# A change to a kernel

A Trainium2 kernel in raw Bass for eight cores. Each change is traced through the code before it is run; then its result is given, and at the end why.

## The inputs

From the reference program:

~~~python
D_MODEL = 1024
BATCH = 2
SEQ = 16384
DEPTH = 2
DEC_BATCH = 8
DEC_SEQ = 16
PAST_LEN = 1024
CHUNK = 64
WINDOW = 128
N_WIN_CHUNKS = WINDOW // CHUNK
HEAD_DIM = 64
N_Q_HEADS = 8
N_KV_HEADS = 2
GROUP = N_Q_HEADS // N_KV_HEADS
ATTN_WIDTH = N_Q_HEADS * HEAD_DIM
KV_WIDTH = N_KV_HEADS * HEAD_DIM
POOL_WINDOWS = (2, 4, 8, 16)
N_POOL_GROUPS = 4
POOL_WIDTH = 512
POOL_GROUP_DIM = POOL_WIDTH // N_POOL_GROUPS
POOL_MAXW = max(POOL_WINDOWS)
POOL_HIST = POOL_MAXW - 1
N_BRANCHES = 2
IN_WIDTH = ATTN_WIDTH + 2 * KV_WIDTH + POOL_WIDTH + N_BRANCHES * D_MODEL
D_FF = 2816
CONV_WIDTH = 3
CONV_HIST = CONV_WIDTH - 1
EPS = 1e-6
NEG_INF = -1e30
kernel_name = "hybrid_streaming_swa_pool_convffn_step"
def setup_inputs(seed: int = 0) -> dict:
    key = jax.random.key(seed)
    ks = jax.random.split(key, 24)
    def nrm(k, shape, scale):
        return jax.random.normal(k, shape, jnp.float32) * scale
    return {
        'x_prompt': nrm(ks[0], (BATCH, SEQ, D_MODEL), 1.0),
        'x_sample': nrm(ks[1], (DEC_BATCH, DEC_SEQ, D_MODEL), 1.0),
        'cache_k': nrm(ks[2], (DEPTH, DEC_BATCH, WINDOW, N_KV_HEADS, HEAD_DIM), 1.0),
        'cache_v': nrm(ks[3], (DEPTH, DEC_BATCH, WINDOW, N_KV_HEADS, HEAD_DIM), 1.0),
        'state_pool': nrm(ks[4], (DEPTH, DEC_BATCH, POOL_HIST, POOL_WIDTH), 1.0),
        'state_conv': nrm(ks[5], (DEPTH, DEC_BATCH, CONV_HIST, 2 * D_FF), 1.0),
        'norm_mix': 1.0 + nrm(ks[6], (DEPTH, D_MODEL), 0.05),
        'w_in': nrm(ks[7], (DEPTH, D_MODEL, IN_WIDTH), D_MODEL ** -0.5),
        'q_norm': 1.0 + nrm(ks[8], (DEPTH, HEAD_DIM), 0.05),
        'k_norm': 1.0 + nrm(ks[9], (DEPTH, HEAD_DIM), 0.05),
        'sinks': nrm(ks[10], (DEPTH, N_Q_HEADS), 1.0),
        'w_pool': nrm(ks[11], (DEPTH, N_POOL_GROUPS, POOL_GROUP_DIM, POOL_GROUP_DIM), POOL_GROUP_DIM ** -0.5),
        'pool_scale': 1.0 + nrm(ks[12], (DEPTH, POOL_WIDTH), 0.05),
        'w_br_attn': nrm(ks[13], (DEPTH, ATTN_WIDTH, D_MODEL), ATTN_WIDTH ** -0.5),
        'w_br_pool': nrm(ks[14], (DEPTH, POOL_WIDTH, D_MODEL), POOL_WIDTH ** -0.5),
        'gate_bias': nrm(ks[15], (DEPTH, N_BRANCHES, D_MODEL), 0.01),
        'w_out': nrm(ks[16], (DEPTH, D_MODEL, D_MODEL), D_MODEL ** -0.5),
        'norm_ffn': 1.0 + nrm(ks[17], (DEPTH, D_MODEL), 0.05),
        'w_up': nrm(ks[18], (DEPTH, D_MODEL, 2 * D_FF), D_MODEL ** -0.5),
        'conv_w': nrm(ks[19], (DEPTH, CONV_WIDTH, 2 * D_FF), CONV_WIDTH ** -0.5),
        'conv_b': nrm(ks[20], (DEPTH, 2 * D_FF), 0.01),
        'w_down': nrm(ks[21], (DEPTH, D_FF, D_MODEL), D_FF ** -0.5),
    }
~~~

## The kernel

This version passes the check below. Parts that the changes do not touch are left out, as marked.

~~~python
from contextlib import ExitStack
import numpy as np
import concourse.bass as bass
import concourse.mybir as mybir
from concourse.bass_utils import run_bass_kernel_spmd
F32 = mybir.dt.float32
BF16 = mybir.dt.bfloat16
ACTF = mybir.ActivationFunctionType
ALU = mybir.AluOpType
NCORES = 8
D = 1024
KT = 8
OWN = 4096
HALO = 384
TS = 16
TP = HALO + OWN
TT = TP + TS
EPS = 1e-6
DFF = 2816
NCH = 44
NJ = 22
PVL = 222
NXS = 4
NFG = 9
FW = 480
N0 = HALO + TS
NE = 194 + TS
MIX_UNITS = [("kv", 2048), ("q", 4096), ("pin", 4096), ("eg0", 4096), ("eg1", 4096), ("eg2", 4096), ("eg3", 4096),
             ("bra", 4096), ("brp", 4096), ("out0", 4096), ("out1", 4096)]
FFN_UNITS = [(f"up{f}", 4096) for f in range(11)] + [(f"dn{u}", 4096 if u < 5 else 2048) for u in range(6)]
UNITS = MIX_UNITS + FFN_UNITS
SIZE = dict(UNITS)
NU = len(UNITS)
UIDX = {n: i for i, (n, _) in enumerate(UNITS)}
OFF_G = [0, 8]
OFF_GB = 16
OFF_PS = 32
OFF_CW = [36, 80, 124]
OFF_CB = 168
OFF_GQ = 212
OFF_GK = 213
OFF_SK = 214
class Banks:
    def __init__(self, n=8):
        self.n = n
        self.clock = 0
        self.rel = {b: b - n for b in range(n)}
        self.busy = set()
        self.old = {}
    def get(self):
        b = min((b for b in range(self.n) if b not in self.busy), key=lambda x: self.rel[x])
        self.busy.add(b)
        return b
    def pair(self):
        c = [b for b in range(0, self.n, 2) if b not in self.busy and b + 1 not in self.busy]
        if not c:
            c = [b for b in range(self.n - 1) if b not in self.busy and b + 1 not in self.busy]
        b = min(c, key=lambda x: max(self.rel[x], self.rel[x + 1]))
        self.busy |= {b, b + 1}
        return b
    def put(self, *bs):
        for b in bs:
            self.clock += 1
            self.busy.discard(b)
            self.rel[b] = self.clock
# ... lines 66 to 75 left out
    g.l, g.i, g.k, g.own, g.last, g.par = l, 0, f"{l}m0", False, False, 0
# ... lines 77 to 87 left out
        g.l, g.i, g.k, g.own, g.last, g.par = l, i, f"{l}m{i}", True, i == 8, i % 2
# ... lines 89 to 108 left out
        g.last = i == NFG - 1
# ... lines 110 to 122 left out
class Slots:
    def __init__(self):
        self.n = 0
        self.ends = {}
    def take(self, ended_by, slot=None):
        if slot is None:
            slot = self.n % NXS
            self.n += 1
        prev = self.ends.get(slot)
        self.ends[slot] = (f"xs{slot}", ended_by) if ended_by[0] == "st" else ("dve_xn", ended_by)
        return slot, prev
def order_of_work(mg, fg, nm):
    sl = Slots()
    out = []
    add = out.append
    ncast = [0]
    def cast():
        if ncast[0] < len(CASTS):
            add(("cast", ncast[0]))
            ncast[0] += 1
    def load(J, p, slot=None):
        J.slot[p], prev = sl.take((J.k, 2 * p + 1), slot)
        add(("load", J, p, prev))
    def rload(g, p, slot=None):
        g.slot[p], prev = sl.take(("st", g.k, p), slot)
        add(("rload", g, p, prev))
    def loads(J):
        for p in range(4):
            load(J, p)
    def scales(J):
        add(("root", J))
        for p in range(4):
            add(("scale", J, p))
    def projections(G, pooled=True):
        vs = [("v", G, t) for t in list(range(len(G.tiles))) + (["s"] if G.samp else [])]
        def p(j):
            return [("pin", G, j), ("win", G, j)] if pooled else []
        def d(j):
            return [("dT", G, j)] if pooled else []
        def q(c):
            return [("qk", G, c), ("sq", G, c)]
        return [q("k") + ([] if pooled else vs), p(3) + q(0) + [("rms", G, "k")], p(2) + q(1) + [("rms", G, 0)], p(1) + q(2) + [("rms", G, 1)] + d(3),
                q(3) + [("rms", G, 2)] + p(0), (vs[:2] if pooled else []) + [("rms", G, 3)] + (vs[2:] if pooled else []), d(2) + d(1) + d(0)
                + ([("pins", G)] if G.samp else []) + [("state", G)]]
    def att(G):
        n = len(G.att)
        steps = [[] for _ in range(2 * n + 1)]
        for a in range(n):
            steps[2 * a].append(("S", G, a))
            steps[2 * a + 1].append(("PV", G, a))
            steps[2 * a + 2].insert(0, ("T", G, a))
        return steps
    def att_close(*Gs):
        A = [(G, a) for G in Gs for a in range(len(G.att))]
        steps = []
        for i in range(len(A) + 2):
            steps.append(([("T",) + A[i - 2]] if 0 <= i - 2 < len(A) else []) + ([("PV",) + A[i - 1]] if 0 <= i - 1 < len(A) else [])
                         + ([("S",) + A[i]] if i < len(A) else []))
        return steps
    def att_wide(*Gs):
        A = [(G, a) for G in Gs for a in range(len(G.att))]
        steps = [[] for _ in range(2 * len(A) + 2)]
        for i, t in enumerate(A):
            steps[2 * i].append(("S",) + t)
            steps[2 * i + 2].insert(0, ("PV",) + t)
            steps[2 * i + 3].append(("T",) + t)
        return steps
    def mixer(l, i, steps):
        G, last = mg[l][i], i == 8
        job = nm[l, "f", 0] if last else nm[l, "m", i + 2] if 1 <= i <= 6 else None
        steps = list(steps)
        if last:
            for n in ("up0", "up1", "up2"):
                add(("wload", l, n))
        if job is not None:
            loads(job)
        for m in range(KT):
            add(("E", G, m))
            if steps:
                out.extend(steps.pop(0))
            if m in (1, 3, 5) and 1 <= i <= 7:
                cast()
            if job is not None:
                if 1 <= m <= 4:
                    add(("stat", job, m - 1))
                if m == 5:
                    add(("fold2", job))
                if m == 6:
                    add(("fold3", job))
            if last and m in (1, 3, 5):
                add(("wload", l, f"up{(m + 5) // 2}"))
                add(("wload", l, f"up{(m + 11) // 2}"))
        if last:
            add(("wload", l, "up9"))
            add(("wload", l, "up10"))
        if job is not None:
            scales(job)
        for p in range(4):
            rload(G, p)
        add(("F", G, 0, 0))
        while steps:
            out.extend(steps.pop(0))
        add(("F", G, 0, 1))
        for c in range(4):
            add(("Fx", G, c))
        add(("F", G, 1, 0))
        for c in range(4, 8):
            add(("Fx", G, c))
    def ffn_up(l, g, mid):
        for j in range(NJ):
            add(("up", g, j, 0))
            add(("up", g, j, 1))
            if j > 0:
                add(("gelu", g, j - 1))
            mid(j)
        add(("gelu", g, NJ - 1))
        if g.last or g.samp:
            add(("cstate", g))
    def ffn_down(l, g, job):
        add(("dn", g, 0, 0, 16))
        if job is not None:
            scales(job)
        for c in range(1, 4):
            add(("dn", g, c, 0, 16))
# ... lines 247 to 256 left out
    def head():
        G0, G1, G2 = mg[0][0:3]
        n0, n1, n2 = (nm[0, "m", i] for i in range(3))
        for p in range(4):
            add(("x2k", n0, p))
        scales(n0)
        add(("xe", G0))
        for p in range(4):
            add(("x2k", n1, p))
        out.extend([("qk", G0, "k"), ("root", n1), ("sq", G0, "k"), ("scale", n1, 0)])
        out.extend([("v", G0, t) for t in (0, 1, 2, "s")])
        out.extend([("scale", n1, 1), ("scale", n1, 2), ("rms", G0, "k")])
        for p in range(4):
            load(n2, p)
        for c in range(4):
            out.extend([("qk", G0, c), ("sq", G0, c)] + ([("rms", G0, c - 1)] if c else []))
        out.extend([("scale", n1, 3), ("qk", G1, "k"), ("sq", G1, "k"), ("rms", G0, 3), ("v", G1, 0), ("v", G1, 1), ("rms", G1, "k"),
                    ("v", G1, 2), ("v", G1, 3), ("wpt", 0)])
        steps = att_wide(G0)
        def piece(*stages):
            out.extend(stages)
            if steps:
                out.extend(steps.pop(0))
        piece(("qk", G1, 0), ("sq", G1, 0))
        piece(("pin", G0, 3), ("win", G0, 3), ("pin", G0, 2), ("win", G0, 2))
        out.extend([("rms", G1, 0)])
        piece(("qk", G1, 1), ("sq", G1, 1))
        add(("dT", G0, 3))
        piece(("pin", G0, 1), ("win", G0, 1), ("pin", G0, 0), ("win", G0, 0))
        out.extend([("rms", G1, 1), ("dT", G0, 2)])
        piece(("qk", G1, 2), ("sq", G1, 2))
        add(("stat", n2, 0))
        piece(("pin", G1, 3))
        out.extend([("rms", G1, 2), ("dT", G0, 1), ("stat", n2, 1)])
        piece(("qk", G1, 3), ("sq", G1, 3))
        out.extend([("dT", G0, 0), ("stat", n2, 2)])
        piece(("pin", G1, 2))
        out.extend([("rms", G1, 3), ("stat", n2, 3), ("fold2", n2)])
        piece(("pin", G1, 1))
        add(("fold3", n2))
        scales(n2)
        for j in (3, 2, 1):
            add(("win", G1, j))
        piece(("qk", G2, "k"), ("sq", G2, "k"))
        piece(("v", G2, 0), ("v", G2, 1), ("rms", G2, "k"), ("v", G2, 2), ("v", G2, 3))
        add(("dT", G1, 3))
        out.extend([("pins", G0), ("state", G0)])
        steps += [[]] * (2 - len(steps)) + att_wide(G1)
        piece(("qk", G2, 0), ("sq", G2, 0))
        piece(("pin", G1, 0), ("win", G1, 0))
        out.extend([("rms", G2, 0), ("dT", G1, 2)])
        piece(("qk", G2, 1), ("sq", G2, 1))
        add(("dT", G1, 1))
        piece(("pin", G2, 3), ("win", G2, 3))
        add(("rms", G2, 1))
        piece(("qk", G2, 2), ("sq", G2, 2))
        add(("dT", G1, 0))
        piece(("pin", G2, 2), ("win", G2, 2))
        add(("rms", G2, 2))
        piece(("qk", G2, 3), ("sq", G2, 3))
        piece(("pin", G2, 1), ("win", G2, 1))
        add(("rms", G2, 3))
        for f in range(4):
            add(("fold", 0, f))
        out.extend([("dT", G2, 3), ("pin", G2, 0), ("win", G2, 0)])
        steps += [[]] * (3 - len(steps))
        for j in (2, 1, 0):
            steps[2 - j] = steps[2 - j] + [("dT", G2, j)]
        return steps
    def change():
        g = fg[0][8]
        G0, G1, G2 = mg[1][0:3]
        n0, n1, n2 = (nm[1, "m", i] for i in range(3))
        def mid(j):
            if j == 0:
                loads(n1)
            if 1 <= j <= 4:
                add(("stat", n1, j - 1))
            if j == 6:
                add(("fold2", n1))
            if j == 7:
                add(("fold3", n1))
            if j == 8:
                scales(n1)
            if j == 10:
                loads(n0)
            if j in (11, 13, 15, 17):
                add(("stat", n0, (j - 11) // 2))
            if j == 18:
                add(("fold2", n0))
            if j == 19:
                add(("fold3", n0))
            if j in (3, 5, 7):
                add(("wload", 1, {3: "kv", 5: "q", 7: "pin"}[j]))
            if j == 13:
                add(("exp", 1))
        ffn_up(0, g, mid)
        add(("tables", 1))
        scales(n0)
        load(n2, 0, 4)
        load(n2, 1, 5)
# ... lines 358 to 375 left out
        steps = att_close(G0, G1)
        for c in range(4, 8):
# ... lines 378 to 384 left out
            if c == 6:
                add(("fold3", n2))
                out.extend([("win", G1, 3), ("win", G1, 2), ("win", G1, 1)])
            add(("dn", g, c, 11, NJ))
        for c in range(4, 8):
            add(("dnx", g, c))
        scales(n2)
        for n in ("eg0", "brp", "bra", "eg1", "out0", "eg2", "eg3", "out1"):
            add(("wload", 1, n))
        add(("dT", G1, 3))
        *parts, rest = projections(G2)
        for p in parts:
            if p[0][0:2] == ("pin", G2):
                if p[0][2] == 3:
                    out.extend([("dT", G1, 2), ("pin", G1, 0), ("win", G1, 0)])
                if p[0][2] == 2:
                    add(("dT", G1, 1))
                if p[0][2] == 1:
                    add(("dT", G1, 0))
            out.extend(p)
            if steps:
                out.extend(steps.pop(0))
        while steps:
            out.extend(steps.pop(0))
        for f in range(4):
            add(("fold", 1, f))
        out.extend(rest)
    for l in range(2):
        begun = head() if l == 0 else []
        for i in range(9):
            steps = begun if i == 0 else att(mg[l][i + 1]) if i < 8 else []
            mixer(l, i, steps)
            if 1 <= i <= 6:
                for p in projections(mg[l][i + 2]):
                    out.extend(p)
        add(("corr", l))
        for g in fg[l]:
            if l == 0 and g.last:
                change()
                continue
            job = None if g.last else nm[l, "f", g.i + 1]
            def mid(j):
                if g.i == 0 and j % 2 == 0 and j >= 10:
                    add(("wload", l, f"dn{j // 2 - 5}"))
                if l == 0 and g.i > 0 and j in (2, 6, 10):
                    cast()
                if job is not None:
                    if j == 9:
                        loads(job)
                    if j in (11, 13, 15, 17):
                        add(("stat", job, (j - 11) // 2))
                    if j == 18:
                        add(("fold2", job))
                    if j == 20:
                        add(("fold3", job))
            ffn_up(l, g, mid)
            ffn_down(l, g, job)
    return out
CASTS = [(0, n) for n, _ in FFN_UNITS] + [(1, n) for n, _ in UNITS]
BASE = 16512
END = 229344
def build(marks, final):
    nc = bass.Bass("TRN2", target_bir_lowering=False)
    def din(name, shape, dt=F32):
        return nc.dram_tensor(name, list(shape), dt, kind="ExternalInput").ap()
    def dout(name, shape, dt=F32):
        return nc.dram_tensor(name, list(shape), dt, kind="ExternalOutput").ap()
# ... lines 452 to 456 left out
    expA_d = din("expA", [128, 8, 128])
    expB_d = din("expB", [128, 8, 128])
# ... lines 459 to 476 left out
    xm = [nc.dram_tensor(f"xm{l}", [KT, 128, TT], F32, kind="Internal").ap() for l in range(2)]
    x1 = nc.dram_tensor("x1", [KT, 128, TT], F32, kind="Internal").ap()
    wb = nc.dram_tensor("wb", [2 * NU, 128, 4096], BF16, kind="Internal").ap()
    with ExitStack() as es:
        off = {}
        def tile(name, shape, dt, at_):
            n = (int(np.prod(shape[1:])) * (4 if dt == F32 else 2) + 31) // 32 * 32
            off[name] = (at_, at_ + n)
            assert at_ + n <= END, name
            return nc.alloc_sbuf_tensor_at(name, list(shape), dt, offset=at_)
        top = [BASE]
        def sb(name, shape, dt):
            t = tile(name, shape, dt, top[0])
            top[0] = off[name][1]
            return t
# ... lines 492 to 512 left out
        def mixw(n):
            wt[n] = sb("w_" + n, [128, SIZE[n]], BF16)
# ... lines 515 to 520 left out
        expAB = [sb(f"exp{i}", [128, 8, 128], F32) for i in range(2)]
        PT = [sb(f"PT{i}", [128, 2, 1024], BF16) for i in range(2)]
        pinb = [sb(f"pinb{i}", [128, 528], F32) for i in range(3)]
        win = [sb(f"win{i}", [128, 528], F32) for i in range(2)]
# ... lines 525 to 555 left out
        dT0 = sb("dT0", [128, 4, 512], BF16)
        qT = sb("qT", [128, 4, 512], BF16)
        mixw("out1")
        mixT = sb("mixT", [128, KT, 512], BF16)
        M = off["mixT"][0]
        onesf = tile("onesf", [128, 128], F32, off["aT0"][0])
        srt = [tile(f"srt{i}", [128, 512], F32, off[f"tg0{i}"][0]) for i in range(2)]
        sq = [tile(f"sq{i}", [128, 512], BF16, off[f"tg1{i}"][0]) for i in range(2)]
        wraw = tile("wraw", [128, 512], F32, off["atok0"][0])
        xst = [tile("xst0", [128, KT, N0], F32, M + 8192 - KT * N0 * 4), tile("xst1", [128, KT, 512], F32, off["w_out0"][0])]
        mixE = tile("mixE", [128, KT, NE], BF16, M)
        xE = tile("xE", [128, KT, NE], BF16, M + 8192 - 2 * KT * NE)
        q1 = [tile("q1a", [128, 4, 512], BF16, off["w_out1"][0]), tile("q1b", [128, 4, 384], BF16, off["xE"][0] - 3072)]
        pq0 = tile("pq0", [128, 4, 16 + HALO - 190], F32, M - 4096)
        xs += [tile(f"xsl{4 + i}", [128, 2, 512], F32, off["w_eg0"][0] + 4096 * i) for i in range(2)]
        top[0] = U0
        for n, sz in FFN_UNITS[:11]:
            wt[n] = sb("w_" + n, [128, sz], BF16)
        ug = [sb(f"ug{i}", [128, FW], F32) for i in range(3)]
        uv = [sb(f"uv{i}", [128, FW], F32) for i in range(3)]
        assert early <= top[0]
        for n, sz in FFN_UNITS[11:]:
            wt[n] = sb("w_" + n, [128, sz], BF16)
        actT = sb("actT", [128, NJ, FW], BF16)
        assert top[0] <= off["q1b"][0], (top[0], off["q1b"])
        psb = es.enter_context(nc.psum_tensor("psb", [128, 8, 512], F32))
        def pvc(l, o, n=1):
            return pv[:, l * PVL + o: l * PVL + o + n]
        def wv(n, k):
            return wt[n][:, 0:SIZE[n]].rearrange("p (k c) -> p k c", k=k)
        mg = [mixer_groups(l) for l in range(2)]
        fg = [ffn_groups(l) for l in range(2)]
        xn, aT, dT = [xn0, xn1], [aT0, aT1], [dT0, dT1]
        for l in range(2):
            for g in mg[l]:
# ... lines 591 to 593 left out
                g.X = g.eX = xn[b]
                g.off = g.qo = 0
                g.eA, g.eD, g.eM, g.q = aT[b], dT[b], mixT, qT
                if g.i == 0:
                    g.off = g.qo = g.C0
                    g.eX, g.eD, g.eM, g.q = xE, dE, mixE, qE
                    g.kx, g.vx = kg0, Vg0
                else:
# ... lines 602 to 619 left out
        nm = {}
        for l in range(2):
            for g in mg[l]:
                J = nm[l, "m", g.i] = Norm()
# ... lines 624 to 626 left out
            for g in fg[l]:
                J = nm[l, "f", g.i] = Norm()
# ... lines 629 to 636 left out
        AG = order_of_work(mg, fg, nm)
        dram = {"xT": xT, "x1": x1, "xm0": xm[0], "xm1": xm[1]}
        def stored_by(src, t, n):
            if src == "xT":
                return []
            gs, segs = (mg[int(src[2])], "rsegs") if src[1] == "m" else (fg[0], "osegs")
            return [g for g in gs for (a, b, u) in (g.rsegs if segs == "rsegs" else g.osegs) if u < t + n and t < u + b - a]
        def rows(x, p, t, n):
            return x[2 * p:2 * p + 2, :, t:t + n].rearrange("k p t -> p k t")
        sems, value, bank = {}, {}, {}
        def sem(name):
            if name not in sems:
                sems[name] = es.enter_context(nc.semaphore(name))
            return sems[name]
        def up(name, key, n=1):
            value[name] = value.get(name, 0) + n
            marks[name, key] = value[name]
            return sem(name), n
        def at(name, key):
            assert not final or (name, key) in marks, (name, key)
            return sem(name), marks.get((name, key), 0)
        sq_turn = {it[1:]: i for i, it in enumerate([it for it in AG if it[0] == "sq"])}
        sq_at = list(sq_turn)
        pin_turn = {it[1:]: i for i, it in enumerate([it for it in AG if it[0] == "pin"])}
        pin_at = list(pin_turn)
        pb_at = [x for x in pin_at if x[0] is not mg[0][0]]
        pb_turn = {x: i for i, x in enumerate(pb_at)}
        def pin_tile(G, j):
            return pq0[:, j, :] if G is mg[0][0] else pinb[pb_turn[G, j] % 3]
        att_turn = {it[1:]: i for i, it in enumerate([it for it in AG if it[0] == "S"])}
        mix_turn = {it[1:]: i for i, it in enumerate([it for it in AG if it[0] == "E"])}
        mix_at = list(mix_turn)
        G0_, GL = mg[0][0], mg[0][8]
        def span_of(G, c):
            return 0 if c == "k" else G.C0
        def flat(G):
            return G.i < 3
        PB = Banks()
        def pe(e):
            def take(key, *ended):
                b = PB.get()
                bank[key] = b
                old = PB.old.get(b)
                PB.old[b] = ended
                return b, old
            def sum_squares(J, kk):
                e.wait_ge(*at("dve_x2" if J.keep == 0 and kk % 2 else "act_x2", (J.k, kk)))
                e.matmul(out=psb[:, bank["n", J.k], J.A:J.B], lhsT=onesf[:, :], rhs=sqx[kk % 3][:, J.A:J.B],
                         start=kk == 0, stop=kk == 7).then_inc(*up("pe_x2", (J.k, kk)))
            e.wait_ge(*at("dve_const", 0))
            for it in AG:
                k, G = it[0], it[1]
                if k == "x2k":
# ... lines 690 to 694 left out
                    if J.keep == 0:
                        sum_squares(J, 2 * p)
                        sum_squares(J, 2 * p + 1)
                elif k == "root" and G.keep is None:
                    b, old = take(("n", G.k), "dve_xn", (G.k, 7))
                    if old:
# ... lines 701 to 706 left out
                elif k == "qk":
# ... lines 708 to 713 left out
                    if G.first and c == 0 and G.l == 0:
                        e.wait_ge(*at("w0_q_a", 0))
                        e.wait_ge(*at("w0_q_b", 0))
                    elif G.first and c in ("k", 0):
# ... lines 718 to 720 left out
                    X, O = (G.X, 0) if c == "k" else (G.eX, G.off)
# ... lines 722 to 776 left out
                elif k == "S":
                    a = it[2]
                    col, n, q0, nkc, kp, vp, kc, vc = G.att[a]
                    if a == 0:
                        e.wait_ge(*at("dve_qk", (G.k, 3)))
                    if nkc == TS:
                        e.wait_ge(*at("kcache", G.l))
                    for X, (kx, nk) in enumerate(((kp, 128), (kc, nkc))):
# ... lines 785 to 790 left out
                        for g in range(2):
                            ins = e.matmul(out=psb[0:nk, b + g, 0:4 * n].rearrange("p (h q) -> p h q", h=4),
                                           lhsT=kx[g * 64:(g + 1) * 64, 0:nk],
                                           rhs=G.q[g * 64:(g + 1) * 64, 0:4, col - G.qo:col - G.qo + n], start=True, stop=True)
                        ins.then_inc(*up("pe_s", (G.k, a, X)))
                        PB.put(b, b + 1)
                elif k == "PV":
# ... lines 798 to 806 left out
                    if a == 0:
                        e.wait_ge(*at("dve_v", (G.k, "s" if G.samp else len(G.tiles) - 1)))
                        if G.i < 2:
                            e.wait_ge(*at("pool_ones", G.l))
# ... lines 811 to 848 left out
                elif k == "E":
# ... lines 850 to 867 left out
                    for a in (1, 0):
# ... lines 869 to 879 left out
                        if m == 0 and a == 0:
                            e.wait_ge(*at("dve_aT", (G.k, len(G.att) - 1)))
                            if G.i == 0:
                                e.wait_ge(*at(f"w{G.l}_bra", G.l))
# ... lines 884 to 946 left out
        def act(e):
# ... lines 948 to 954 left out
            for it in AG:
# ... lines 956 to 967 left out
                elif k == "stat":
# ... lines 969 to 973 left out
                    e.wait_ge(*at(f"xs{s}", ("ld", J.k, p)))
                    if J.zero is not None:
                        e.wait_ge(*at("pool_zero", (J.k, p)))
                    for h in range(2):
# ... lines 978 to 981 left out
                        e.activation(out=sqx[b][:, J.A:J.B], in_=xs[s][:, h, J.A:J.B],
                                     func=ACTF.Square).then_inc(*up("act_x2", (J.k, kk)))
                elif k == "fold2":
                    e.wait_ge(*at(f"{G.adds}_x2s", (G.k, 7)))
                    for h in range(2):
                        e.activation(out=sqx[1][64 - h * 64:128 - h * 64, G.A:G.B], in_=sqx[0][h * 64:64 + h * 64, G.A:G.B],
                                     func=ACTF.Copy).then_inc(*up("act_fold", (G.k, h)))
                elif k == "fold3":
                    e.wait_ge(*at(f"{G.adds}_hl", (G.k, "sub")))
                    e.activation(out=nhl[0:64, 0, G.A:G.B], in_=nhl[0:64, 1, G.A:G.B],
                                 func=ACTF.Copy).then_inc(*up("act_hl", G.k))
                elif k == "root":
                    o = psb[:, bank["n", G.k], G.A:G.B]
                    if G.keep is None:
                        e.wait_ge(*at("pe_norm", G.k))
                    else:
                        e.wait_ge(*at("pe_x2", (G.k, 7)))
                    e.activation(out=o, in_=o, func=ACTF.Ln, bias=epst[:, 0:1], scale=1.0).then_inc(*up("act_nl", G.k))
                    e.wait_ge(*at("act_nl", G.k))
                    e.activation(out=o, in_=o, func=ACTF.Exp, scale=-0.5).then_inc(*up("act_root", G.k))
                elif k == "sq":
                    c = it[2]
                    a, n = span_of(G, c), sq_turn[G, c]
                    if c == "k" and G.i >= 3:
                        e.wait_ge(*at("dve_mix", (mg[G.l][G.i - 2].k, 7)))
                    if G.l == 1 and G.first and c == "k":
                        e.wait_ge(*at("pool_mul", ("0f8", NJ - 3)))
                        e.wait_ge(*at("dve_mul", ("0f8", NJ - 1)))
                    if n >= 2:
                        e.wait_ge(*at("pe_rms", (sq_at[n - 2][0].k, sq_at[n - 2][1])))
                    e.wait_ge(*at("pe_qk", (G.k, c)))
                    e.activation(out=sq[n % 2][:, a:G.N], in_=psb[:, bank["qk", G.k, c], a:G.N],
                                 func=ACTF.Square).then_inc(*up("act_sq", (G.k, c)))
                elif k == "rms":
                    c = it[2]
                    a, n = span_of(G, c), sq_turn[G, c]
                    if n >= 2:
                        e.wait_ge(*at("dve_qk", (sq_at[n - 2][0].k, sq_at[n - 2][1])))
                    e.wait_ge(*at("pe_rms", (G.k, c)))
                    r = srt[n % 2][:, a:G.N]
                    e.activation(out=r, in_=psb[:, bank["rms", G.k, c], a:G.N], func=ACTF.Ln, bias=epst[:, 0:1],
                                 scale=1.0).then_inc(*up("act_ln", (G.k, c)))
                    e.wait_ge(*at("act_ln", (G.k, c)))
                    e.activation(out=r, in_=r, func=ACTF.Exp, scale=-0.5).then_inc(*up("act_rt", (G.k, c)))
                elif k == "pin":
                    j = it[2]
                    pb, b = pin_tile(G, j), bank["pin", G.k, j]
                    if pb_turn.get((G, j), 0) >= 3:
                        P, pj = pb_at[pb_turn[G, j] - 3]
# ... lines 1031 to 1046 left out
                elif k == "S":
                    a = it[2]
                    n, nkc = G.att[a][1], G.att[a][3]
                    for X, nk in ((0, 128), (1, nkc)):
                        b = bank["s", G.k, a, X]
                        o = psb[0:nk, b:b + 2, 0:4 * n]
                        e.wait_ge(*at("pe_s", (G.k, a, X)))
                        e.activation(out=o, in_=o, func=ACTF.Exp, scale=0.125).then_inc(*up("act_exp", (G.k, a, X)))
                elif k == "fold":
                    l, f = it[1:]
                    e.wait_ge(*at("pe_fold", (l, f, 1)))
                    e.activation(out=wv("brp", 4)[:, f, 0:512], in_=psb[:, bank["fo", l, f, 0], :],
                                 func=ACTF.Copy).then_inc(*up("act_br", (l, f)))
                elif k == "E":
                    m = it[2]
                    n = mix_turn[G, m]
                    if n == 0:
                        e.wait_ge(*at("dve_hgb", 0))
                    if m == 0 and G.i + 1 < 9:
                        e.wait_ge(*at("dve_qk", (mg[G.l][max(2, G.i + 1)].k, 3)))
                    if n >= 2:
                        P, pm = mix_at[n - 2]
                        e.wait_ge(*at("dve_mix", (P.k, pm)))
                    for a in range(2):
                        e.wait_ge(*at("pe_gate", (G.k, m, a)))
                        c = G.l * 16 + a * 8 + m
                        e.activation(out=tg[a][n % 2][:, G.C0:G.N], in_=psb[:, bank["g", G.k, m, a], G.C0:G.N], func=ACTF.Tanh,
                                     bias=hgb[:, c:c + 1], scale=0.5).then_inc(*up("act_tanh", (G.k, m, a)))
                elif k == "up":
                    j, h = it[2:]
                    b = bank["up", G.k, j, h]
                    n = (G.l * NFG + G.i) * NJ + j
# ... lines 1079 to 1082 left out
                    e.activation(out=(uv if h else ug)[n % 3][:, 0:G.NN], in_=psb[:, b, 2:G.NP], func=ACTF.Identity,
                                 bias=pvc(G.l, OFF_CB + c), scale=pvc(G.l, OFF_CW[2] + c)).then_inc(*up("act_ev", (G.k, j, h)))
                    if G.last or G.samp:
                        if j == 0 and h == 0 and G.l == 1:
                            e.wait_ge(*at("st_hs" if G.samp else "st_hp", 0))
                        o, lo = (hpo, G.n) if G.last else (hso, G.NP - 2)
                        e.activation(out=o[:, c, :], in_=psb[:, b, lo:lo + 2], func=ACTF.Copy).then_inc(*up("act_st", (G.k, j, h)))
                elif k == "gelu":
# ... lines 1091 to 1096 left out
                elif k == "wload":
# ... lines 1098 to 1110 left out
                    elif n in ("kv", "q", "pin"):
                        e.wait_ge(*at("pe_up", ("0f8", {"kv": 1, "q": 3, "pin": 5}[n], 1)))
                    elif n == "eg0":
                        e.wait_ge(*at("dve_xn", (mg[1][2].k, 3)))
# ... lines 1115 to 1128 left out
        def add_squares(e, J, p):
            for h in range(2):
                kk = 2 * p + h
                if kk == 0:
                    continue
                e.wait_ge(*at("act_x2", (J.k, kk)))
                if kk > 1:
                    e.wait_ge(*at(f"{J.adds}_x2s", (J.k, kk - 1)))
                e.tensor_tensor(out=sqx[0][:, J.A:J.B], in0=sqx[0][:, J.A:J.B], in1=sqx[1 + kk % 2][:, J.A:J.B],
                                op=ALU.add).then_inc(*up(f"{J.adds}_x2s", (J.k, kk)))
        def halves_of_sum(e, J):
            A, B = J.A, J.B
            e.wait_ge(*at("act_fold", (J.k, 1)))
            e.tensor_tensor(out=sqx[0][:, A:B], in0=sqx[0][:, A:B], in1=sqx[1][:, A:B],
                            op=ALU.add).then_inc(*up(f"{J.adds}_hl", (J.k, "sum")))
            if J in norm_before:
                e.wait_ge(*at("pe_norm", norm_before[J].k))
            e.wait_ge(*at(f"{J.adds}_hl", (J.k, "sum")))
            e.tensor_copy(out=nhl[:, 1, A:B], in_=sqx[0][:, A:B]).then_inc(*up(f"{J.adds}_hl", (J.k, "high")))
            e.wait_ge(*at(f"{J.adds}_hl", (J.k, "high")))
            e.tensor_tensor(out=nhl[:, 0, A:B], in0=sqx[0][:, A:B], in1=nhl[:, 1, A:B],
                            op=ALU.subtract).then_inc(*up(f"{J.adds}_hl", (J.k, "sub")))
        def dve(e):
# ... lines 1152 to 1159 left out
            for it in AG:
# ... lines 1161 to 1190 left out
                elif k == "xe":
                    e.wait_ge(*at("dve_xn", (G.k, 7)))
                    e.tensor_copy(out=xE[:, :, 0:G.N - G.C0], in_=G.X[:, :, G.C0:G.N]).then_inc(*up("dve_xe", G.k))
                elif k == "rms":
                    c = it[2]
                    r, b = srt[sq_turn[G, c] % 2], bank["qk", G.k, c]
                    if c == "k" and G.i >= 3:
                        P = mg[G.l][G.i - 1]
                        e.wait_ge(*at("pe_s", (P.k, len(P.att) - 1, 1)))
                    if c == "k" and G.l == 1 and (G.samp or G.last):
                        e.wait_ge(*at("st_kn" if G.samp else "st_kp", 0))
# ... lines 1202 to 1208 left out
                    for (lo, hi, dst) in to:
                        ins = e.scalar_tensor_tensor(out=dst, in0=psb[:, b, lo:hi], scalar=pvc(G.l, OFF_GK if c == "k" else OFF_GQ),
                                                     in1=r[:, lo:hi], op0=ALU.mult, op1=ALU.mult)
                    ins.then_inc(*up("dve_qk", (G.k, c)))
                elif k == "v":
                    t = it[2]
                    n = TS if t == "s" else 128
                    src = psb[0:n, bank["v", G.k, t], 0:128]
                    if t == 0 and G.i >= 3:
                        P = mg[G.l][G.i - 1]
                        e.wait_ge(*at("pe_pv", (P.k, len(P.att) - 1)))
                    if t == "s" or (G.last and t == 3):
                        if (G.l, t) != (0, "s"):
# ... lines 1222 to 1293 left out
                elif k == "PV":
                    a = it[2]
                    n, pi, b = G.att[a][1], att_turn[G, a] % 2, bank["pv", G.k, a]
                    O = psb[0:n, b:b + 2, 0:260].rearrange("p g (h e) -> p g h e", h=4)
# ... lines 1298 to 1309 left out
                elif k == "T":
# ... lines 1311 to 1313 left out
                    e.wait_ge(*at("pe_t", (G.k, a)))
                    e.tensor_copy(out=G.eA[:, :, col - G.off:col - G.off + n], in_=o[:, 0:4, 0:n]).then_inc(*up("dve_aT", (G.k, a)))
                elif k == "fold":
                    l, f = it[1:]
# ... lines 1318 to 1342 left out
                elif k == "up":
# ... lines 1344 to 1346 left out
                    b = bank["up", G.k, j, h]
                    e.wait_ge(*at("act_st" if G.last or G.samp else "act_ev", (G.k, j, h)))
                    e.scalar_tensor_tensor(out=u, in0=psb[:, b, 1:1 + G.NN], scalar=pvc(G.l, OFF_CW[1] + c), in1=u,
                                           op0=ALU.mult, op1=ALU.add).then_inc(*up("dve_tap1", (G.k, j, h)))
# ... lines 1351 to 1384 left out
        for (G, j) in pin_at:
            win_first[G, j] = 1 - z
            z = win_last[G, j] = (1 - z + j) % 2
        def first_load(e, n, parts=1):
            h = SIZE[n] // parts
            for i in range(parts):
                e.dma_start(out=wt[n][:, i * h:(i + 1) * h], in_=wun[UIDX[n], :, i * h:(i + 1) * h]).then_inc(*up(f"w0_{n}_{'ab'[i]}" if parts > 1 else "w0_" + n, 0, 16))
        def pool(e):
# ... lines 1393 to 1410 left out
            for it in AG:
# ... lines 1412 to 1421 left out
                elif k == "win":
# ... lines 1423 to 1425 left out
                    if G.own:
                        P = mg[G.l][G.i - 1]
# ... lines 1428 to 1435 left out
                    for s in range(j + 1):
# ... lines 1437 to 1443 left out
                        if s == 0 and i > 0:
                            Q, qj = pin_at[i - 1]
                            e.wait_ge(*at("pool_win", (Q.k, qj, qj)))
                        if s > 0:
                            e.wait_ge(*at("pool_win", (G.k, j, s - 1)))
                        e.tensor_tensor(out=win[z][:, lo:16 + n], in0=cur[:, lo:16 + n], in1=cur[:, lo - d:16 + n - d],
                                        op=ALU.add).then_inc(*up("pool_win", (G.k, j, s)))
                        cur, z = win[z], 1 - z
                    if G.l == 1 and G.i == 0 and j == 3:
                        e.wait_ge(*at("st_ph", 0))
                    e.tensor_copy(out=phist[:, j, :], in_=pb[:, n:n + 16]).then_inc(*up("pool_ph", (G.k, j)))
                elif k == "E" and G.l == 0 and G.i == 0 and it[2] == 0:
                    e.wait_ge(*at("pe_s", (mg[0][1].k, len(mg[0][1].att) - 1, 1)))
                    e.wait_ge(*at("dve_dT", (G.k, 0)))
                    first_load(e, "out1")
                elif k == "cast":
                    n = it[1]
                    l, u = CASTS[n]
                    i = l * NU + UIDX[u]
                    if n >= 4:
                        e.wait_ge(*at(f"cast{n % 4}", CASTS[n - 4]))
                    e.dma_start(out=wb[i, :, 0:SIZE[u]], in_=wun[i, :, 0:SIZE[u]]).then_inc(*up(f"cast{n % 4}", (l, u), 16))
                elif k == "corr":
                    l = it[1]
                    w0, w1, hs = pvc(l, OFF_CW[0], NCH), pvc(l, OFF_CW[1], NCH), hists[l]
# ... lines 1469 to 1502 left out
        def sp(e):
            e.dma_start(out=pv[:, 0:PVL], in_=pvec[:, 0:PVL]).then_inc(*up("c_pv", 0, 16))
            e.dma_start(out=xst[0][:, 0:2, :], in_=x0p[0]).then_inc(*up("xst0_0", 0, 16))
            e.dma_start(out=xst[0][:, 4:6, :], in_=x0p[2]).then_inc(*up("xst0_2", 0, 16))
            e.dma_start(out=hvt[:], in_=hv_d).then_inc(*up("c_hv", 0, 16))
            e.dma_start(out=xst[1][:, 0:2, :], in_=rows(xT, 0, HALO, 512)).then_inc(*up("xst1_0", 0, 16))
            e.dma_start(out=xst[1][:, 4:6, :], in_=rows(xT, 2, HALO, 512)).then_inc(*up("xst1_2", 0, 16))
            e.wait_ge(*at("c_pv", 0))
            e.dma_start(out=pv[:, PVL:], in_=pvec[:, PVL:]).then_inc(*up("c_pv", 1, 16))
            e.dma_start(out=invc[:], in_=invc_d).then_inc(*up("c_invc", 0, 16))
            e.dma_start(out=wraw[:], in_=wpt_d[0]).then_inc(*up("c_wpt", 0, 16))
            e.dma_start(out=sph[0][:], in_=sph_d[0]).then_inc(*up("c_sph", 0, 16))
            e.wait_ge(*at("c_sph", 0))
            e.dma_start(out=sph[1][:], in_=sph_d[1]).then_inc(*up("c_sph", 1, 16))
            for it in AG:
                k, G = it[0], it[1]
                if k == "load":
                    J, p, prev = it[1:]
                    s = J.slot[p]
                    if J.k == "0m2" and p == 0:
                        e.wait_ge(*at("w0_q_a", 0))
                        for i, d in enumerate((expA_d, expB_d)):
                            e.dma_start(out=expAB[i][:], in_=d).then_inc(*up(f"exp{i}", 0, 16))
                    if prev:
                        e.wait_ge(*at(*prev))
                    if s >= NXS and p == 0:
                        e.wait_ge(*at("pe_up", ("0f8", NJ - 1, 1)))
                        e.wait_ge(*at("pool_mul", ("0f8", NJ - 3)))
                        e.wait_ge(*at("dve_mul", ("0f8", NJ - 1)))
                    for (a, b, t) in J.segs:
                        for g in stored_by(J.src, t, b - a):
                            e.wait_ge(*at(f"xs{g.slot[p]}", ("st", g.k, p)))
                        e.dma_start(out=xs[s][:, :, a:b], in_=rows(dram[J.src], p, t, b - a)).then_inc(*up(f"xs{s}", ("ld", J.k, p), 16))
                elif k == "rload":
                    g, p, prev = it[1:]
# ... lines 1538 to 1551 left out
                elif k == "dnx":
                    m = it[2]
                    p, h = m // 2, m % 2
                    s = G.slot[p]
                    if G.l == 1 and G.last:
                        if h == 0:
                            e.wait_ge(*at("dve_dn", (G.k, m)))
# ... lines 1559 to 1565 left out
                elif k == "state":
                    if G.samp:
                        e.wait_ge(*at("dve_qk", (G.k, "k")))
                        e.dma_start(out=kTs_o[G.l], in_=kn32s[:, :]).then_inc(*up("st_kn", G.l, 16))
                        e.wait_ge(*at("dve_pss", G.k))
                        e.dma_start(out=ps_o[G.l], in_=pss[:, :, :]).then_inc(*up("st_pss", G.l, 16))
                    if G.last:
                        e.wait_ge(*at("dve_qk", (G.k, "k")))
                        e.dma_start(out=kTo_o[G.l], in_=kn32p[:, :]).then_inc(*up("st_kp", G.l, 16))
                        e.wait_ge(*at("pool_ph", (G.k, 0)))
# ... lines 1576 to 1595 left out
                elif k == "exp":
                    e.wait_ge(*at("pe_up", ("0f8", 11, 1)))
                    for i, d in enumerate((expA_d, expB_d)):
                        e.dma_start(out=expAB[i][:], in_=d).then_inc(*up(f"exp{i}", 1, 16))
                elif k == "tables":
                    e.wait_ge(*at("pe_up", ("0f8", NJ - 1, 1)))
# ... lines 1602 to 1611 left out
def build_nc():
    marks = {}
    build(marks, False)
    return build(marks, True)
def _fm(a, k):
    C = a.shape[1]
    return np.ascontiguousarray(a.reshape(k, 128, C).transpose(1, 0, 2)).reshape(128, k * C)
def _pack_units(w_in, w_br_attn, w_br_pool, w_out, w_up, w_down):
    out = np.zeros((2 * NU, 128, 4096), np.float32)
    def put(l, n, a):
        out[l * NU + UIDX[n], :, 0:a.shape[1]] = a
# ... lines 1623 to 1677 left out
_NC_CACHE = {}
def kernel(x_prompt, x_sample, cache_k, cache_v, state_pool, state_conv,
# ... lines 1680 to 1687 left out
    B = x_prompt.shape[0]
# ... lines 1689 to 1713 left out
    R = res.results
# ... lines 1715 to 1722 left out
    def kfix(a):
        return np.ascontiguousarray(a.transpose(0, 2, 1)).reshape(2, a.shape[2], 2, 64)
    def pfix(a):
        return np.ascontiguousarray(a[:, :, :, 1:16].transpose(0, 3, 2, 1)).reshape(2, 15, 512)
    def cfix(a):
        return np.ascontiguousarray(a.transpose(0, 3, 2, 1)).reshape(2, 2, NCH * 128)
# ... lines 1729 to 1741 left out
~~~

## The check

Each version is built for the chip and then run in the instruction-level simulator with its race detector on. The run must end, and the outputs must be finite and agree with the reference within bounds. A version can fail by a data race, a semaphore race, a deadlock, NaN or inf, wrong values, a read of memory that it has not written, or a refusal by the build. The simulator fills memory that was never written with NaN and refuses most reads of bytes that still belong to an earlier tile. The race detector takes semaphore waits and drains, with what follows from them, as order. Queue order serves between TensorE's matmuls and transposes, except in the row-tile case below; on another engine it does not order a compute instruction's write after an earlier compute instruction's read, whatever the distance. It also counts as data races, when nothing orders them, two engines on one PSUM bank and 32-partition quadrant, reads included; two matmuls from different row tiles of one tiling mode into one bank and quadrant; and two Pool instructions in which different Q7 cores both read or both write the same 16 partitions, the cores being counted from each operand's start partition. A wait on an engine's compute instruction covers its earlier compute instructions. Most reads of SBUF or PSUM bytes last written under another tensor's name are refused, padding included.

## Change 1, to the kernel above

~~~diff
--- before.py
+++ after.py
@@ -189,7 +189,7 @@
         return steps
     def mixer(l, i, steps):
         G, last = mg[l][i], i == 8
-        job = nm[l, "f", 0] if last else nm[l, "m", i + 2] if 1 <= i <= 6 else None
+        job = nm[l, "f", 0] if last else nm[l, "m", i + 2] if l <= i <= 6 else None
         steps = list(steps)
         if last:
             for n in ("up0", "up1", "up2"):
@@ -266,8 +266,6 @@
         out.extend([("qk", G0, "k"), ("root", n1), ("sq", G0, "k"), ("scale", n1, 0)])
         out.extend([("v", G0, t) for t in (0, 1, 2, "s")])
         out.extend([("scale", n1, 1), ("scale", n1, 2), ("rms", G0, "k")])
-        for p in range(4):
-            load(n2, p)
         for c in range(4):
             out.extend([("qk", G0, c), ("sq", G0, c)] + ([("rms", G0, c - 1)] if c else []))
         out.extend([("scale", n1, 3), ("qk", G1, "k"), ("sq", G1, "k"), ("rms", G0, 3), ("v", G1, 0), ("v", G1, 1), ("rms", G1, "k"),
@@ -279,49 +277,27 @@
                 out.extend(steps.pop(0))
         piece(("qk", G1, 0), ("sq", G1, 0))
         piece(("pin", G0, 3), ("win", G0, 3), ("pin", G0, 2), ("win", G0, 2))
-        out.extend([("rms", G1, 0)])
+        add(("rms", G1, 0))
         piece(("qk", G1, 1), ("sq", G1, 1))
         add(("dT", G0, 3))
         piece(("pin", G0, 1), ("win", G0, 1), ("pin", G0, 0), ("win", G0, 0))
         out.extend([("rms", G1, 1), ("dT", G0, 2)])
         piece(("qk", G1, 2), ("sq", G1, 2))
-        add(("stat", n2, 0))
-        piece(("pin", G1, 3))
-        out.extend([("rms", G1, 2), ("dT", G0, 1), ("stat", n2, 1)])
+        add(("dT", G0, 1))
+        piece(("pin", G1, 3), ("win", G1, 3))
+        out.extend([("rms", G1, 2), ("dT", G0, 0)])
         piece(("qk", G1, 3), ("sq", G1, 3))
-        out.extend([("dT", G0, 0), ("stat", n2, 2)])
-        piece(("pin", G1, 2))
-        out.extend([("rms", G1, 3), ("stat", n2, 3), ("fold2", n2)])
-        piece(("pin", G1, 1))
-        add(("fold3", n2))
-        scales(n2)
-        for j in (3, 2, 1):
-            add(("win", G1, j))
-        piece(("qk", G2, "k"), ("sq", G2, "k"))
-        piece(("v", G2, 0), ("v", G2, 1), ("rms", G2, "k"), ("v", G2, 2), ("v", G2, 3))
-        add(("dT", G1, 3))
-        out.extend([("pins", G0), ("state", G0)])
-        steps += [[]] * (2 - len(steps)) + att_wide(G1)
-        piece(("qk", G2, 0), ("sq", G2, 0))
-        piece(("pin", G1, 0), ("win", G1, 0))
-        out.extend([("rms", G2, 0), ("dT", G1, 2)])
-        piece(("qk", G2, 1), ("sq", G2, 1))
-        add(("dT", G1, 1))
-        piece(("pin", G2, 3), ("win", G2, 3))
-        add(("rms", G2, 1))
-        piece(("qk", G2, 2), ("sq", G2, 2))
-        add(("dT", G1, 0))
-        piece(("pin", G2, 2), ("win", G2, 2))
-        add(("rms", G2, 2))
-        piece(("qk", G2, 3), ("sq", G2, 3))
-        piece(("pin", G2, 1), ("win", G2, 1))
-        add(("rms", G2, 3))
+        piece(("pin", G1, 2), ("win", G1, 2))
+        out.extend([("rms", G1, 3), ("pins", G0), ("state", G0), ("dT", G1, 3)])
+        steps = att_wide(G1)
+        piece(("pin", G1, 1), ("win", G1, 1))
+        add(("pin", G1, 0))
         for f in range(4):
             add(("fold", 0, f))
-        out.extend([("dT", G2, 3), ("pin", G2, 0), ("win", G2, 0)])
-        steps += [[]] * (3 - len(steps))
+        add(("win", G1, 0))
+        steps = steps[1:]
         for j in (2, 1, 0):
-            steps[2 - j] = steps[2 - j] + [("dT", G2, j)]
+            steps[6 - 2 * j] = steps[6 - 2 * j] + [("dT", G1, j)]
         return steps
     def change():
         g = fg[0][8]
@@ -414,7 +390,7 @@
         for i in range(9):
             steps = begun if i == 0 else att(mg[l][i + 1]) if i < 8 else []
             mixer(l, i, steps)
-            if 1 <= i <= 6:
+            if l <= i <= 6:
                 for p in projections(mg[l][i + 2]):
                     out.extend(p)
         add(("corr", l))
@@ -565,7 +541,7 @@
         xst = [tile("xst0", [128, KT, N0], F32, M + 8192 - KT * N0 * 4), tile("xst1", [128, KT, 512], F32, off["w_out0"][0])]
         mixE = tile("mixE", [128, KT, NE], BF16, M)
         xE = tile("xE", [128, KT, NE], BF16, M + 8192 - 2 * KT * NE)
-        q1 = [tile("q1a", [128, 4, 512], BF16, off["w_out1"][0]), tile("q1b", [128, 4, 384], BF16, off["xE"][0] - 3072)]
+        q1 = [qT, tile("q1b", [128, 4, 384], BF16, off["xE"][0] - 3072)]
         pq0 = tile("pq0", [128, 4, 16 + HALO - 190], F32, M - 4096)
         xs += [tile(f"xsl{4 + i}", [128, 2, 512], F32, off["w_eg0"][0] + 4096 * i) for i in range(2)]
         top[0] = U0
@@ -670,7 +646,7 @@
         def span_of(G, c):
             return 0 if c == "k" else G.C0
         def flat(G):
-            return G.i < 3
+            return G.i < 2 + G.l
         PB = Banks()
         def pe(e):
             def take(key, *ended):
@@ -1002,7 +978,7 @@
                 elif k == "sq":
                     c = it[2]
                     a, n = span_of(G, c), sq_turn[G, c]
-                    if c == "k" and G.i >= 3:
+                    if c == "k" and G.i >= 2 + G.l:
                         e.wait_ge(*at("dve_mix", (mg[G.l][G.i - 2].k, 7)))
                     if G.l == 1 and G.first and c == "k":
                         e.wait_ge(*at("pool_mul", ("0f8", NJ - 3)))
@@ -1063,7 +1039,7 @@
                     if n == 0:
                         e.wait_ge(*at("dve_hgb", 0))
                     if m == 0 and G.i + 1 < 9:
-                        e.wait_ge(*at("dve_qk", (mg[G.l][max(2, G.i + 1)].k, 3)))
+                        e.wait_ge(*at("dve_qk", (mg[G.l][max(1 + G.l, G.i + 1)].k, 3)))
                     if n >= 2:
                         P, pm = mix_at[n - 2]
                         e.wait_ge(*at("dve_mix", (P.k, pm)))
@@ -1453,7 +1429,6 @@
                         e.wait_ge(*at("st_ph", 0))
                     e.tensor_copy(out=phist[:, j, :], in_=pb[:, n:n + 16]).then_inc(*up("pool_ph", (G.k, j)))
                 elif k == "E" and G.l == 0 and G.i == 0 and it[2] == 0:
-                    e.wait_ge(*at("pe_s", (mg[0][1].k, len(mg[0][1].att) - 1, 1)))
                     e.wait_ge(*at("dve_dT", (G.k, 0)))
                     first_load(e, "out1")
                 elif k == "cast":
@@ -1514,15 +1489,16 @@
             e.dma_start(out=sph[0][:], in_=sph_d[0]).then_inc(*up("c_sph", 0, 16))
             e.wait_ge(*at("c_sph", 0))
             e.dma_start(out=sph[1][:], in_=sph_d[1]).then_inc(*up("c_sph", 1, 16))
+            e.wait_ge(*at("w0_q_a", 0))
+            for i, d in enumerate((expA_d, expB_d)):
+                e.dma_start(out=expAB[i][:], in_=d).then_inc(*up(f"exp{i}", 0, 16))
             for it in AG:
                 k, G = it[0], it[1]
                 if k == "load":
                     J, p, prev = it[1:]
                     s = J.slot[p]
                     if J.k == "0m2" and p == 0:
-                        e.wait_ge(*at("w0_q_a", 0))
-                        for i, d in enumerate((expA_d, expB_d)):
-                            e.dma_start(out=expAB[i][:], in_=d).then_inc(*up(f"exp{i}", 0, 16))
+                        e.wait_ge(*at("w0_eg0", 0))
                     if prev:
                         e.wait_ge(*at(*prev))
                     if s >= NXS and p == 0:
~~~

### Trace

**1. The diff, hunk by hunk.**
- `mixer`: `job` exists for `l <= i <= 6`, so layer 0 gains a job at i = 0 (`nm[0,"m",2]`).
- `head`: the four `load(n2, p)`, the `stat`, `fold2`, `fold3` and `scales` of n2, and all G2 projection stages leave. The G1 `pin`/`win` stages and the `dT` stages are reordered, `pins`/`state` of G0 come before `dT(G1,3)`, and the `steps` list is cut differently.
- Main loop: `projections(mg[l][i+2])` also runs for l = 0, i = 0.
- `q1[0]` becomes `qT`; tile `q1a` (in `w_out1`) disappears.
- `flat` becomes `G.i < 2 + G.l`.
- ACT `sq`: the `dve_mix` wait applies from `2 + G.l`.
- ACT `E`: waits `dve_qk` of `max(1 + G.l, G.i + 1)`.
- Pool `E`: the `pe_s` wait before `first_load(e, "out1")` goes.
- SP: the `expAB` loads move before the loop; the 0m2 load waits `w0_eg0`.

**2. Attention steps of G0.** `att_wide` gives 2n + 2 steps. The `v` stages of G0 are 0, 1, 2 and "s", and NE is 194 + 16. The att list is made in left-out lines; 194 queries at 128 per block would be two blocks, with the sample three, so 8 steps. Does `steps = att_wide(G1)` discard any? The pieces before it are qk0, pin G0 3/2, qk1, pin G0 1/0, qk2, pin G1 3, qk3 and pin G1 2: eight. Under that count the last T of G0 is emitted with the eighth piece and nothing is lost.

**3. Attention steps of G1.** Four blocks of 128 give 10 steps: S at 0, 2, 4, 6; PV at 2, 4, 6, 8; T at 3, 5, 7, 9. The piece with `("pin", G1, 1)` pops step 0. Does `steps = steps[1:]` drop work? It drops original step 1, which holds nothing. Eight entries remain, original 2 to 9. `steps[6 - 2 * j]` is 2, 4, 6 for j = 2, 1, 0, all in range. `mixer` pops one per m = 0..7, so the last T comes at m = 7, before G1's own `E`.

**4. The Pool chain through `win`.** The two `win` buffers alternate. `win(G1,2)` uses buffer 1−z, then z; its second write reuses the buffer that `dT(G1,3)` reads. `win(G1,1)` likewise meets `dT(G1,2)` at s = 1. The exact waits are left out. Suppose Pool blocks there: `dT(G1,2)` is reached on DVE after E m = 2. Its inputs include tanh m = 0..2 and the attention, neither of which follows the blocked `win` on Pool. The ACT stages between are `pin(G1,0)`, `fold`, E and `stat(n2,0)`; `pin(G1,0)` reuses the `pinb` of G1,3, the fourth in a rotation of three, read by the earlier `win(G1,3)` and `dT(G1,3)`. No cycle shows. If the n2 adds are on Pool, `stat(n2,1)` stands after ACT's E m = 2, so DVE can still reach `dT(G1,2)`.

**5. `pins(G0)` before `dT(G1,3)`.** If a DVE part of `pins` needed a Pool part queued behind `win(G1,2)`, a cycle would arise. The stage bodies are left out; the printed `dve_pss` shows only that DVE has a part in `pins`. This remains an unseen place and gives no finding.

**6. `qT` as G1's query tile.** Shape [128, 4, 512] BF16, as `q1a` had. `xst1` is 16384 bytes from `w_out0`, and may cover `dT0` and `qT` if these follow directly. Could G1's q writes meet reads of `xst1`? The rms stage of G1 follows its `qk` matmuls, which need the complete normalised input. The DVE reads behind `dve_xn` are thereby before `pe_qk`, ACT `sq`, `pe_rms` and then ACT's root. The square reads stand before `pe_x2` and ACT `root`. Data dependence orders the old reads before the q writes, and G1 writes the columns before S reads them.

**7. G2 overwriting `qT`.** DVE `rms` waits `pe_s` of the previous group only for `G.i >= 3`, and the diff leaves that alone. Is the write for 0m2 a race with S of G1? G2's projections come after `mixer(0,0)`, hence after every S of G1 in PE order. ACT `sq` waits `pe_qk` of G2, ACT `rms` waits `pe_rms` of G2; both increments stand later on PE, and a wait covers that engine's earlier instructions. The DVE product reads the root that ACT makes after this. The missing wait is therefore implied. The same holds for `v`: its PSUM result comes from a PE instruction after the last PV of G1.

**8. `tg`, `srt` and `sq` sharing bytes.** `srt` lies on tg0 and `sq` on tg1. At 0m0, m = 0, ACT waits `dve_qk("0m1", 3)`, the last rms emitted so far. Keeping index 2 there would have awaited work emitted later, but the index is now max(1, 1) = 1. At 0m1 it is 2. For layer 1 the value is max(2, i + 1), as before. In the other direction, `sq` of G2 "k" in layer 0 waits `dve_mix("0m0", 7)` because 2 >= 2. Layer 1's threshold stays 3. Closed on both sides.

**9. `first_load(out1)` without `pe_s`.** `w_out1` spans M−8192 to M. `q1a` held M−8192 to M−4096; `pq0` is at M−4096 with 4·210·4 = 3360 bytes; `xst0` begins at M−4608. With `q1a` gone, no S reads here. `dve_dT(0m0, 0)` covers the earlier DVE work, `xst0` scaling included. Could the Pool copy of `pq0` into `phist` for (G0,0) still be reading? It follows `pool_win(G0,0,0)`. Pool's later `win(G1,2)` waits `pool_win(G1,3,3)`, an increment after that copy, and Pool reaches E m = 0 only afterwards. That wait closes it.

**10. Loads, slots and semaphores.** n2 still takes slots 0 to 3 first, then the rloads of G0, whose previous users end in `dve_xn` of n2. `scales(n2)` comes before those rloads. In SP's loop the n2 load was the first load stage, so moving `expAB` ahead keeps the same wait `w0_q_a`. `w0_eg0` is the name `first_load` forms with `parts=1`; its call is left out, so the name cannot be confirmed. The eg0 weights are needed by E m = 0, ahead of `stat(n2, 0)`.

**11. `xn0` and `flat`.** Scaling n2 overwrites xn0. Its readers for G0 are the PE projections and `xe`; all are now emitted well before n2's `pe_norm`, on which its root waits. G0's gates read `xE`. The uses of `flat` are left out.

**12. Weighing.** No printed line gives a fault. Unseen are the `w0_eg0` call, the `pins` body and the `flat` waits. The riskiest new access is G2's DVE write to `qT` after G1's S; `e.wait_ge(*at("pe_rms", (G.k, c)))` orders it through PE's sequence. The forecast is a pass.

Verdict before the run: it passes the check (chance of passing: 75 in 100).

### Result

The version passed the check.

## Why change 1 passed

A near version deadlocked:

~~~text
DeadlockException: Deadlock detected!
simulate(): machine quiescent with 5 timeline(s) still parked — deadlock:
  Core 0: DVE waits for ACT, ACT waits for DVE.
  Core 0: DVE is stuck at I-28315 (EventSemaphore, just before kernel.py:1304): act_tanh (Sem142) is 0 and must be >= 2. ACT I-21801 (Activation, kernel.py:1049) would add 1, but comes 2 instructions after I-21799, where ACT is stuck; 287 more instructions would add to it.
[cut]
~~~

From that version to this one:

~~~diff
--- before.py
+++ after.py
@@ -647,5 +647,5 @@
             return 0 if c == "k" else G.C0
         def flat(G):
-            return G.i < 3
+            return G.i < 2 + G.l
         PB = Banks()
         def pe(e):
@@ -979,5 +979,5 @@
                     c = it[2]
                     a, n = span_of(G, c), sq_turn[G, c]
-                    if c == "k" and G.i >= 3:
+                    if c == "k" and G.i >= 2 + G.l:
                         e.wait_ge(*at("dve_mix", (mg[G.l][G.i - 2].k, 7)))
                     if G.l == 1 and G.first and c == "k":
@@ -1040,5 +1040,5 @@
                         e.wait_ge(*at("dve_hgb", 0))
                     if m == 0 and G.i + 1 < 9:
-                        e.wait_ge(*at("dve_qk", (mg[G.l][max(2, G.i + 1)].k, 3)))
+                        e.wait_ge(*at("dve_qk", (mg[G.l][max(1 + G.l, G.i + 1)].k, 3)))
                     if n >= 2:
                         P, pm = mix_at[n - 2]
@@ -1430,5 +1430,4 @@
                     e.tensor_copy(out=phist[:, j, :], in_=pb[:, n:n + 16]).then_inc(*up("pool_ph", (G.k, j)))
                 elif k == "E" and G.l == 0 and G.i == 0 and it[2] == 0:
-                    e.wait_ge(*at("pe_s", (mg[0][1].k, len(mg[0][1].att) - 1, 1)))
                     e.wait_ge(*at("dve_dT", (G.k, 0)))
                     first_load(e, "out1")
~~~

The easiest place to break was the first ACT trip of `E`, group 0m0. Because G2's projections now follow `mixer(0, 0)`, DVE issues `rms` for 0m2 after the mix of 0m0. The line that keeps it right is `max(1 + G.l, G.i + 1)`: in layer 0 at i = 0 it gives 1, and ACT waits for `dve_qk` of ("0m1", 3), which `head` emits before the mixer.

The near version had `max(2, G.i + 1)`, so ACT waited for ("0m2", 3). That product stands behind DVE's work on `E`, which needs `act_tanh` >= 2, the two gates of m = 0. ACT had produced 0: the message's one plus 287 more are all 2·9·8·2 = 288 tanh increments. ACT was stuck two instructions before the first tanh; in the printed order that is the `dve_qk` wait, followed by `pe_gate` and the activation, and the message says that ACT waits for DVE. The message does not name that semaphore.

The rule comes from the message and the code: each of two in-order engines waits for an instruction queued behind the other's wait. The near diff's other lines (`flat`, the `sq` wait, the dropped `pe_s` wait) were not run separately. The old index stood safely in the passing kernel because `head` then emitted `rms` of G2 before the mixer.

On a chip. No chip run of this version is shown, and a pass in the simulator leaves that open.

The trace in hindsight. The forecast was right. Step 8 decided it: it saw that "Keeping index 2 there would have awaited work emitted later", which is the near version's cycle. One list is short: step 4 says "The ACT stages between are `pin(G1,0)`, `fold`, E and `stat(n2,0)`", but ACT also runs the exponentials of `S` for G1 there. Steps 2 (block count), 4 (`win` waits), 5 (`pins`), 6 (the gap after `w_out0`), 10 (`w0_eg0`) and 11 (`flat`) rested partly on left-out lines. The result settles that `w0_eg0` exists as a mark and that neither `pins(G0)` before `dT(G1,3)` nor the `win` chain deadlocked in the simulator.

To carry over. When a group's projections move behind another group's mixer, recheck every wait that names a group by index: the awaited stage must not stand, on its engine, behind work that needs an instruction queued behind that wait on the waiting engine.
